# A change to a kernel

A Trainium2 kernel in raw Bass. Each change is traced through the code before it is run; then its result is given, and at the end why.

## The inputs

From the reference program:

~~~python
D_MODEL = 1024
BATCH = 1
SEQ = 256
DEPTH = 2
DEC_BATCH = 8
DEC_SEQ = 8
PAST_LEN = 1024
PAGE_SIZE = 128
D_MIX = D_MODEL
D_A = D_MIX // 2
H_A = 4
DV_A = D_A // H_A
DQK_A = DV_A // 2
D_B = D_MIX - D_A
H_B = 4
DK_B = D_B // H_B
DV_B = D_B // H_B
CONV_W = 4
CHUNK = 64
Q_BLOCK = 128
D_FF = 2816
N_EXPERTS = 8
TOP_K = 2
D_FF_E = 2816
ALPHA = (2 * DEPTH) ** 0.25
BETA_INIT = (8 * DEPTH) ** -0.25
LN_EPS = 1e-5
N_DENSE = (DEPTH + 1) // 2
N_MOE = DEPTH // 2
A_Q = 2 * H_A * DQK_A
A_K = 2 * H_A * DQK_A
A_V = H_A * DV_A
B_QKV = 3 * D_B
B_BETA = H_B
B_DECAY = H_B
B_GATE = D_B
D_IN = A_Q + A_K + A_V + B_QKV + B_BETA + B_DECAY + B_GATE
SPLIT_IDX = (A_Q, A_Q + A_K, A_Q + A_K + A_V, A_Q + A_K + A_V + B_QKV,
             A_Q + A_K + A_V + B_QKV + B_BETA, A_Q + A_K + A_V + B_QKV + B_BETA + B_DECAY)
kernel_name = 'hymba_diffattn_gdn_deepnorm_adaln_step'
~~~

The reference program's inputs, by name, type and shape:

~~~text
x_prompt: float32 [1, 256, 1024]
x_sample: float32 [8, 8, 1024]
cache_k: float32 [2, 80, 128, 4, 128]
cache_v: float32 [2, 80, 128, 4, 128]
state_conv: float32 [2, 8, 3, 1536]
state_delta: float32 [2, 8, 4, 128, 128]
page_table: int32 [8, 8]
c_prompt: float32 [1, 1024]
c_sample: float32 [8, 1024]
w_in: float32 [2, 1024, 3592]
w_out: float32 [2, 1024, 1024]
lam_params: float32 [2, 4, 64]
subln_a: float32 [2, 128]
conv_w: float32 [2, 4, 1536]
a_log: float32 [2, 4]
dt_bias: float32 [2, 4]
norm_b: float32 [2, 128]
ada_w: float32 [2, 1024, 6144]
ada_b: float32 [2, 6144]
ln1_g: float32 [2, 1024]
ln1_b: float32 [2, 1024]
ln2_g: float32 [2, 1024]
ln2_b: float32 [2, 1024]
dense_w_up: float32 [1, 1024, 5632]
dense_w_down: float32 [1, 2816, 1024]
moe_router: float32 [1, 1024, 8]
moe_router_b: float32 [1, 8]
moe_w_up: float32 [1, 8, 1024, 5632]
moe_w_down: float32 [1, 8, 2816, 1024]
~~~

## The kernel

This version passes the check below. Parts that the changes do not touch are left out, as marked.

~~~python
from contextlib import ExitStack
import math
import numpy as np
import concourse.bass as bass
from concourse import mybir
ALU = mybir.AluOpType
ACT = mybir.ActivationFunctionType
AX = mybir.AxisListType
F32 = mybir.dt.float32
I32 = mybir.dt.int32
P = 128
D = 1024
KT = D // P
SEQ = 256
NSEQ = 8
DSEQ = 8
NS = NSEQ * DSEQ
NTOK = SEQ + NS
DEPTH = 2
H = 4
DQK = 64
# ... lines 22 to 30 left out
PB = 3 + SEQ + NSEQ * (3 + DSEQ) + 1
# ... lines 32 to 37 left out
TILES = [(0, 128), (128, 128), (256, 64)]
# ... lines 39 to 55 left out
C_ID, C_TRI, C_TRIS, C_SAME, C_LEV = 0, 128, 256, 320, 384
# ... lines 57 to 61 left out
C_PAIR = C_GRP + 9
C_KQ = C_PAIR + 64
C_QV = C_KQ + 64
NC = C_QV + 8
# ... lines 66 to 73 left out
SMALL = [(32, 4), (64, 2), (128, 1)]
# ... lines 75 to 77 left out
def places(ci, cj):
    M = SMALL[cj][0]
# ... lines 80 to 134 left out
def trunk_kernel(nc, x_p, x_s, cache_k, cache_v, st_conv, st_delta, ptab, c_p, c_s, w_in, w_out, lam_p,
# ... lines 136 to 138 left out
    with ExitStack() as ctx:
# ... lines 140 to 143 left out
        ps = ctx.enter_context(nc.psum_tensor("ps", [P, 8, 512], F32))
        xT = sb("xT", [P, KT, NTOK])
        hT = sb("hT", [P, KT, NTOK])
# ... lines 147 to 149 left out
        pB = big[:, 12 * NTOK:].rearrange("p (f t) -> p f t", t=PB)
# ... lines 151 to 174 left out
        C = sb("C", [P, NC])
        onesm = sb("onesm", [P, P])
        mean1 = sb("mean1", [P, P])
        cols = sb("cols", [P, 4])
# ... lines 179 to 182 left out
        small = sb("small", [P, 128])
# ... lines 184 to 193 left out
        Sp = sb("Sp", [P, H, P])
# ... lines 195 to 210 left out
            return kring[:, n, :] if n < 4 else khome[:, n - 4, :]
        ptr = ptb[:, 0:4, :].rearrange("p a n -> p (a n)").rearrange("p (a n) -> p a n", a=2)
# ... lines 213 to 226 stand in the diff
        off[0] = 0
        hrow = cut(3 * D).rearrange("p (a n) -> p a n", a=3)
# ... lines 229 to 238 left out
        ident = C[:, C_ID:C_ID + P]
        tri = C[:, C_TRI:C_TRI + P]
        def c3(t, a):
            return t.rearrange("p (h t) -> p h t", h=H)[:, :, 0:a]
# ... lines 243 to 250 left out
        s_adE = sem("mod_rows")
# ... lines 252 to 315 left out
        s_S0 = sem("state_loaded")
        s_gG = sem("g_sums")
        s_gGc = sem("g_sums_copied")
        s_gE = sem("g_exp")
        s_gK = sem("g_kk_kq_k")
        s_gkd = sem("g_kdec")
        s_lm = sem("g_level_mask")
        s_g1 = sem("g_level_P")
        s_g1c = sem("g_level_P_copied")
        s_g2 = sem("g_level_Q")
        s_g2c = sem("g_level_updated")
        s_gR = sem("g_kS")
        s_gRc = sem("g_rT")
        s_gRt = sem("g_r_psum")
        s_gr = sem("g_r")
        s_gV = sem("g_vnew_psum")
        s_gv = sem("g_vnew")
        s_gO = sem("g_o_psum")
        s_gS = sem("g_state_psum")
        s_gSc = sem("g_state")
        s_gkm = sem("g_kdec_masked")
        s_kq = sem("g_kq_packed")
        s_kqS = sem("g_kq_states")
        s_kqc = sem("g_kq_states_copied")
        s_goa = sem("g_o_added")
        s_goq = sem("g_o_squared")
        s_gos = sem("g_o_summed")
        s_gor = sem("g_o_rstd")
        s_mB = sem("gdn_mixed")
# ... lines 345 to 388 left out
        def mods(l, half=0, gate=False):
# ... lines 390 to 543 left out
        def _(pool):
# ... lines 545 to 548 left out
            nc.gpsimd.memset(cols[:, 2:3], -0.5 * math.log(P)).then_inc(s_ones, 1)
            nc.gpsimd.memset(cols[:, 3:4], 1.0).then_inc(s_ones, 1)
# ... lines 551 to 557 left out
            for l in range(DEPTH):
                if l > 0:
                    pool.wait_ge(s_mB, 3 * l)
# ... lines 561 to 578 left out
                store(k_p[l, 0].rearrange("(a p) h d -> p a (h d)", p=P), kst[:, 0:2, :])
                store(k_s[l].rearrange("s t h d -> (s t) (h d)"), kst[0:NS, 2, :])
# ... lines 581 to 588 stand in the diff
                pool.wait_ge(s_gSc, 34 * l + 34)
                store(dl_s[l].rearrange("s h k v -> k s h v"), Ss)
# ... lines 591 to 597 left out
        def _(pe):
            mm, tr = nc.tensor.matmul, nc.tensor.transpose
# ... lines 600 to 615 left out
            def fill(n, b):
                for _ in range(n):
                    mm(ps[:, b, 0:P], onesm[:], mean1[:], start=True, stop=True)
# ... lines 619 to 698 left out
            def small_slot(ci, cj, j, i):
                M, G = SMALL[cj]
# ... lines 701 to 726 left out
            def turn_small(cj, c, i):
                M, G = SMALL[cj]
# ... lines 729 to 752 left out
            def down_small(cj, d, i):
                M, G = SMALL[cj]
# ... lines 755 to 831 left out
            def ada_rows(l, q, k, bank):
                pos = ada_pos(l, q, k)
                pe.wait_ge(*full(pos))
                for g in range(4):
                    m = mm(ps[32 * g:32 * g + 32, bank, :], siluC[:, k, :], ring[:, pos % RING, 512 * g:512 * (g + 1)],
                           start=(k == 0), stop=(k == KT - 1))
                m.then_inc(s_chunk, 1)
            def ada_turn(l, q, bank):
                pe.wait_ge(s_adE, 3 * l + q + 1)
                out = ps[:, bank, 0:144].rearrange("p (g t j) -> p g t j", g=4, t=4)
                for t in range(4):
                    m = mm(out[:, :, t, :], mrow[:, t * P:(t + 1) * P],
                           ident.rearrange("p (g j) -> p g j", g=4)[:, :, 0:9], start=True, stop=True)
                m.then_inc(s_adT, 1)
# ... lines 846 to 850 left out
            for l in range(DEPTH):
# ... lines 852 to 1030 left out
                def next_rows(ks):
                    if l == 0:
                        for k in ks:
                            ada_rows(1, 0, k, 6)
                fill(12, 7)
                pe.wait_ge(s_bt, l + 1)
# ... lines 1037 to 1045 stand in the diff
                    mm(ps[0:nt, 0, 4:8], same, gcol, start=True, stop=True)
                    for h in range(H):
                        mm(ps[:, 1, h * P:h * P + nt], gcol[:, h:h + 1].to_broadcast([nt, P]), triT, start=True, stop=True)
                    for h in range(H):
                        m = mm(ps[:, 2, h * P:h * P + nt], bcol[:, h:h + 1].to_broadcast([nt, P]), ident[0:nt, 0:nt],
                               start=True, stop=True)
                    m.then_inc(s_gG, 1)
                    kT = pB[:, 4:8, c0:c0 + nt]
                    qT = pB[:, 0:4, c0:c0 + nt]
                    for h in range(H):
                        mm(ps[0:nt, 3, h * P:h * P + nt], kT[:, h, :], kT[:, h, :], start=True, stop=True)
                    for h in range(H):
                        mm(ps[0:nt, 4, h * P:h * P + nt], kT[:, h, :], qT[:, h, :], start=True, stop=True)
                    for h in range(H):
# ... lines 1060 to 1100 stand in the diff
                            for h in range(H):
# ... lines 1102 to 1182 stand in the diff
                pe.wait_ge(s_gkd, 3 * l + 1)
# ... lines 1184 to 1199 stand in the diff
                for c in range(4):
                    w = take(POS_WO[l] + c)
# ... lines 1202 to 1236 left out
        def _(act):
# ... lines 1238 to 1248 left out
            def ln_mod(n, l, half):
# ... lines 1250 to 1252 left out
                for k in range(KT):
                    act.wait_ge(s_xn, 4 * n + k // 2 + 1)
                    A(hT[:, k, 0:SEQ], xc[:, k, 0:SEQ], ACT.Identity, scale=mod[:, l, 24 * half + 8 + k, 0:1],
                      bias=mod[:, l, 24 * half + k, 0:1]).then_inc(s_h, 1)
            def ln_post(n, l, half):
                ln_stats(n)
                for k in range(KT):
                    act.wait_ge(s_xn, 4 * n + k // 2 + 1)
                    c = 32 * half + 8 * l + k
                    A(xT[:, k, :], xc[:, k, :], ACT.Identity, scale=vecT[:, 2, c:c + 1],
                      bias=vecT[:, 2, c + 16:c + 17]).then_inc(s_lnin, 1)
# ... lines 1264 to 1276 left out
            def mod_rows(l, q, bank):
                act.wait_ge(s_chunk, ada_pos(l, q, KT - 1) + 1)
                if l or q:
                    act.wait_ge(s_adT, 3 * l + q)
                A(mrow, ps[:, bank, :], ACT.Copy).then_inc(s_adE, 1)
            ln_stats(0)
            for l in range(DEPTH):
# ... lines 1284 to 1333 left out
                for u in range(8):
# ... lines 1335 to 1337 left out
                    for m_ in range(2):
                        m = A(scb[:, u % 2, 512 * m_:512 * m_ + nk], scb[:, u % 2, 512 * m_:512 * m_ + nk], ACT.Exp,
                              bias=small[:, 100 + 4 * (u % 2) + m_:101 + 4 * (u % 2) + m_],
# ... lines 1341 to 1380 left out
                def rows_out(i, a):
                    act.wait_ge(s_sV, 2 * (NPAIR * l + i) + a + 1)
                    A(ob[:, a, :], ps[:, 7 - 2 * a, 0:P], ACT.Copy).then_inc(s_ob, 1)
                def turned_out(i):
                    act.wait_ge(s_oT, NPAIR * l + i + 1)
                    A(oA[:, :, bass.ds(SEQ + i * (2 * DSEQ), 2 * DSEQ)].rearrange("p h (a t) -> p h a t", a=2),
                      ps[:, 6, 0:64].rearrange("p (a h t) -> p h a t", a=2, h=H), ACT.Copy).then_inc(s_sO, 1)
# ... lines 1388 to 1412 left out
                def rinv_out(g):
                    act.wait_ge(s_os, H * l + g + 1)
# ... lines 1415 to 1485 stand in the diff
                    for j in range(UP):
                        act.wait_ge(s_chunk, pos + 2 * j + 1 + e * MLP_POS)
# ... lines 1488 to 1490 left out
                def pack(ci, cj, i):
                    N = places(ci, cj)[3]
                    for k in range(KT):
                        act.wait_ge(s_xeT, KT * i + k + 1)
                        A(XE[:, k, 0:N], ps[:, k, 0:N], ACT.Copy).then_inc(s_xe, 1)
# ... lines 1496 to 1506 left out
                def silu_small(cj, c, i):
                    M, G = SMALL[cj]
# ... lines 1509 to 1519 left out
                def turn_small(cj, c, i):
                    M, G = SMALL[cj]
# ... lines 1522 to 1572 left out
        def _(dve):
# ... lines 1574 to 1612 left out
            def mod_add(l, q, bank):
                dve.wait_ge(s_adT, 3 * l + q + 1)
                for h in range(2):
                    f = 16 * q + 8 * h
                    V.scalar_tensor_tensor(out=mod[:, l, f:f + 8, :], in0=ps[:, bank, 72 * h:72 * h + 72].rearrange("p (f j) -> p f j", j=9),
                                           scalar=1.0 if (q, h) in ((0, 1), (2, 0)) else 0.0,
                                           in1=vecT[:, 0, 48 * l + f:48 * l + f + 8].rearrange("p (f o) -> p f o", o=1).to_broadcast([P, 8, 9]),
                                           op0=ALU.add, op1=ALU.add).then_inc(s_modev, 1)
            ln(0)
            for l in range(DEPTH):
# ... lines 1623 to 1725 left out
                def pair(i):
# ... lines 1727 to 1734 left out
                    V.tensor_reduce(small[:, 108:109], scb[:, 0, :], AX.X, ALU.max, negate=True).then_inc(s_sM, 1)
# ... lines 1736 to 1755 left out
                V.memset(Sp[:], 0.0)
                def level_mask(T, v):
                    nt = TILES[T][1]
# ... lines 1759 to 1818 stand in the diff
                        link(V.tensor_tensor(c3(rT, nt), c3(ps[:, 1, :], nt), c3(Gb_, nt), ALU.mult))
                    link(V.tensor_tensor(c3(rT, nt), pB[:, 8:12, c0:c0 + nt], c3(rT, nt), ALU.subtract))
                    V.tensor_tensor(c3(rT, nt), c3(rT, nt), c3(bbs_, nt), ALU.mult).then_inc(s_gRc, 1)
                def prompt_state(T):
                    nt = P
                    dve.wait_ge(s_gS, 6 * l + T + 1)
# ... lines 1825 to 1838 stand in the diff
                    dve.wait_ge(s_gR, 3 * l + 3)
                    dve.wait_ge(s_gkd, 3 * l + 3)
# ... lines 1841 to 1851 stand in the diff
                            masked_keys(h + 2)
                def mix(T):
                    c0, nt = TILES[T]
                    dve.wait_ge(s_gor, 3 * l + T + 1)
                    g3 = sG[:, 0:H * nt].rearrange("p (h t) -> p h t", h=H)
                    link(V.tensor_tensor(c3(oG, nt), c3(oG, nt), g3, ALU.mult))
                    V.scalar_tensor_tensor(out=mixT[:, 4:8, c0:c0 + nt], in0=c3(oG, nt), scalar=vecT[:, 0, 98 + l:99 + l],
                                           in1=pA[:, 8:12, c0:c0 + nt], op0=ALU.mult, op1=ALU.mult).then_inc(s_mB, 1)
                prepare(0)
                prepare(1)
# ... lines 1862 to 1884 stand in the diff
                    dve.wait_ge(s_chunk, POS_WO[l] + c + 1)
# ... lines 1886 to 1924 left out
                def ff_small(cj, c, i):
                    M, G = SMALL[cj]
# ... lines 1927 to 1938 left out
                def rows(ci, cj, i):
                    M, G = SMALL[cj]
# ... lines 1941 to 2074 left out
~~~

## The check

Each version is built for the chip and then run in the instruction-level simulator with its race detector on. The run must end, and the outputs must be finite and agree with the reference within bounds. A version can fail by a data race, a semaphore race, a deadlock, NaN or inf, wrong values, a read of memory that it has not written, or a refusal by the build. The simulator fills memory that was never written with NaN and refuses most reads of bytes that still belong to an earlier tile.

## Change 1, to the kernel above

~~~diff
--- before.py
+++ after.py
@@ -213,14 +213,19 @@
         off[0] = 0
         Ss = cut(NSEQ * H * P).rearrange("p (s h v) -> p s h v", s=NSEQ, h=H)
         g4 = lambda: cut(512)
-        Gb_e, bbs, DT, LT, QK, LM, X, XT, PP, rT, rr, vn, kd, _, oG, sG = [g4() for _ in range(16)]
-        qd = hT[:, :, :].rearrange("p k t -> p (k t)")[:, 0:512]
+        Gb1, bbs1, DT, LT, QK1, X1, PP1, XT1, qd1, rT, rr, vn, kd1, s2, oG, sG = [g4() for _ in range(16)]
+        flat = hT[:, :, :].rearrange("p k t -> p (k t)")
+        qd0 = flat[:, 0:512]
+        Gb2, bbs2, QK2, XT2, qd2 = [flat[:, 512 + 256 * i:768 + 256 * i] for i in range(5)]
+        kd2, X2 = flat[:, 1792:2304], flat[:, 2304:2560]
+        LM2, PP2 = s2[:, 0:256], s2[:, 256:512]
+        LT2 = LT[:, 64:320]
         off[0] = 0
-        Gb_e1, bbs1, QK1, XT1, qd1, kd1, X1, PP1 = [g4() for _ in range(8)]
-        PREP = [(Gb_e, bbs, QK, XT, qd, kd, DT, LT, LM, X, PP), (Gb_e1, bbs1, QK1, XT1, qd1, kd1, rT, rr, vn, X1, PP1),
-                (Gb_e, bbs, QK, XT, qd, kd, DT, LT, LM, X, PP)]
-        LEVEL_BANKS = [(6, 7, 0), (1, 2, 3), (6, 7, 0)]
-        kdm = (DT, LT), (LM, X)
+        Gb0, bbs0, QK0, XT0, kd0, LM0, X0, PP0 = [g4() for _ in range(8)]
+        PREP = [(Gb0, bbs0, QK0, XT0, qd0, kd0, DT, LT, LM0, X0, PP0), (Gb1, bbs1, QK1, XT1, qd1, kd1, rT, rr, vn, X1, PP1),
+                (Gb2, bbs2, QK2, XT2, qd2, kd2, QK2, LT2, LM2, X2, PP2)]
+        LEVEL_BANKS = [(6, 7, 0), (1, 2, 3), (7, 5, 0)]
+        kdm = (DT, LT), (X1, PP1)
         base = NSEQ * H * P + 2 * 512
         kqp = region[:, base:base + H * 144].rearrange("p (h s j) -> p h s j", h=H, s=9)
         Rsb = region[:, base + 3 * 512:base + 5 * 512]
@@ -581,8 +586,7 @@
                 pool.wait_ge(s_tailc, l + 1)
                 store(cv_p[l, 0], rowb[0:3, :])
                 store(cv_s[l].rearrange("s r n -> (s r) n"), rowb[3:27, :])
-                pool.wait_ge(s_gor, 3 * l + 2)
-                pool.wait_ge(s_mB, 3 * l + 2)
+                pool.wait_ge(s_gSc, 34 * l + 1)
                 pool.dma_start(Ss, st_delta[l].rearrange("s h k v -> k s h v")).then_inc(s_S0, 16)
                 pool.wait_ge(s_gSc, 34 * l + 2)
                 store(dl_p[l, 0].rearrange("h k v -> k h v"), Sp[:])
@@ -1037,9 +1041,7 @@
                 pe.wait_ge(s_l2d, 4 * (l + 1))
                 def prepare(T):
                     c0, nt = TILES[T]
-                    smp = T == 2
-                    triT = C[0:nt, C_TRIS:C_TRIS + nt] if smp else tri
-                    same = C[0:nt, C_SAME:C_SAME + nt] if smp else onesm[:]
+                    triT, same = tri, onesm[:]
                     gcol = small[0:nt, 24 + 4 * T:28 + 4 * T]
                     bcol = small[0:nt, 36 + 4 * T:40 + 4 * T]
                     mm(ps[0:nt, 0, 0:4], triT, gcol, start=True, stop=True)
@@ -1060,41 +1062,34 @@
                         m = tr(ps[0:nt, 5, h * P:(h + 1) * P], kT[:, h, :], ident)
                     m.then_inc(s_gK, 1)
                 def levels(tiles):
-                    nt = TILES[tiles[0]][1]
-                    lev = 3 if tiles[0] == 2 else 7
-                    w = len(tiles)
-                    for v in range(lev):
+                    nt, w = P, len(tiles)
+                    for v in range(7):
                         for x, T in enumerate(tiles):
-                            i0 = 17 * l + (14 if T == 2 else 0) + w * v + x
+                            i0 = 17 * l + w * v + x
                             LM_, X_ = c3(PREP[T][8], nt), c3(PREP[T][9], nt)
                             if v == 0:
-                                X_ = ident.rearrange("p (o t) -> p o t", o=1).to_broadcast([P, H, P])[:, :, 0:nt]
-                            if T == 2:
-                                fill(2 if v else 9, 1 if v else 7)
-                            elif v == 0 and x == 1:
-                                fill(16, 7)
+                                X_ = ident.rearrange("p (o t) -> p o t", o=1).to_broadcast([P, H, P])
+                                if x == 1:
+                                    fill(16, 7)
                             pe.wait_ge(s_lm, i0 + 1)
                             if v == 0:
                                 pe.wait_ge(s_gE, 3 * l + T + 1)
                             else:
                                 pe.wait_ge(s_g2c, i0 - w + 1)
                             for h in range(H):
-                                m = mm(ps[0:nt, LEVEL_BANKS[T][0], h * P:h * P + nt], LM_[0:nt, h, :], X_[0:nt, h, :],
-                                       start=True, stop=True)
+                                m = mm(ps[:, LEVEL_BANKS[T][0], h * P:(h + 1) * P], LM_[:, h, :], X_[:, h, :], start=True, stop=True)
                             m.then_inc(s_g1, 1)
-                        if w == 2 and 1 <= v <= H:
+                        if 1 <= v <= H:
                             g = v - 1
                             pe.wait_ge(s_oq, H * l + g + 1)
                             if g >= 2:
                                 pe.wait_ge(s_or, H * l + g - 1)
                             mm(ps[:, 4 + g % 2, 0:NTOK], onesm[:], ctmp[:, g % 2, :], start=True, stop=True).then_inc(s_os, 1)
                         for x, T in enumerate(tiles if v else ()):
-                            i1 = 14 * l + (12 if T == 2 else 0) + w * (v - 1) + x
+                            i1 = 14 * l + w * (v - 1) + x
                             XT_, PP_ = c3(PREP[T][3], nt), c3(PREP[T][10], nt)
-                            if T == 2:
-                                fill(1, 1)
                             pe.wait_ge(s_g1c, i1 + 1)
-                            if v < lev - 1:
+                            if v < 6:
                                 for h in range(H):
                                     mm(ps[0:nt, LEVEL_BANKS[T][1], h * P:h * P + nt], XT_[0:nt, h, :], PP_[0:nt, h, :],
                                        start=True, stop=True)
@@ -1102,81 +1097,152 @@
                                 m = mm(ps[0:nt, LEVEL_BANKS[T][2], h * P:h * P + nt], PP_[0:nt, h, :], XT_[0:nt, h, :],
                                        start=True, stop=True)
                             m.then_inc(s_g2, 1)
-                def outputs(T):
+                nS, kS, qS = NS, pB[:, 4:8, SEQ:NTOK], pB[:, 0:4, SEQ:NTOK]
+                half = lambda b, h, n=NS: ps[0:n, b, h * NS:(h + 1) * NS]
+                def sample_gates():
+                    triT, same = C[0:NS, C_TRIS:C_TRIS + NS], C[0:NS, C_SAME:C_SAME + NS]
+                    mm(ps[0:NS, 5, 0:4], triT, small[0:NS, 32:36], start=True, stop=True)
+                    mm(ps[0:NS, 5, 4:8], same, small[0:NS, 32:36], start=True, stop=True)
+                    for h in range(H):
+                        mm(half(0, h, P), small[0:NS, 32 + h:33 + h].to_broadcast([NS, P]), triT, start=True, stop=True)
+                    for h in range(H):
+                        m = mm(half(0, H + h, P), small[0:NS, 44 + h:45 + h].to_broadcast([NS, P]), ident[0:NS, 0:NS], start=True, stop=True)
+                    m.then_inc(s_gG, 1)
+                def sample_products():
+                    for h in range(H):
+                        mm(half(7, h), kS[:, h, :], kS[:, h, :], start=True, stop=True)
+                    for h in range(H):
+                        mm(half(7, H + h), kS[:, h, :], qS[:, h, :], start=True, stop=True)
+                def sample_keys():
+                    pe.wait_ge(s_gGc, 3 * l + 3)
+                    for h in range(H):
+                        m = tr(ps[0:NS, 5, h * P:(h + 1) * P], kS[:, h, :], ident)
+                    m.then_inc(s_gK, 1)
+                def sample_level(v, which):
+                    i0, i1 = 17 * l + 14 + v, 14 * l + 12 + v - 1
+                    LM_, X_, XT_, PP_ = [c3(PREP[2][i], NS)[0:NS] for i in (8, 9, 3, 10)]
+                    if which == 1:
+                        if v == 0:
+                            X_ = ident.rearrange("p (o t) -> p o t", o=1).to_broadcast([P, H, P])[0:NS, :, 0:NS]
+                        pe.wait_ge(s_lm, i0 + 1)
+                        if v:
+                            pe.wait_ge(s_g2c, i0)
+                        for h in range(H):
+                            m = mm(ps[0:NS, 7, h * P:h * P + NS], LM_[:, h, :], X_[:, h, :], start=True, stop=True)
+                        m.then_inc(s_g1, 1)
+                        return
+                    pe.wait_ge(s_g1c, i1 + 1)
+                    if v < 2:
+                        for h in range(H):
+                            mm(ps[0:NS, 5, h * P:h * P + NS], XT_[:, h, :], PP_[:, h, :], start=True, stop=True)
+                    for h in range(H):
+                        m = mm(ps[0:NS, 0, h * P:h * P + NS], PP_[:, h, :], XT_[:, h, :], start=True, stop=True)
+                    m.then_inc(s_g2, 1)
+                def prompt_right(T):
                     c0, nt = TILES[T]
-                    n = 3 * l + T
-                    smp = T == 2
-                    Gb_, bbs_, QK_, XT_, qd_, kd_ = PREP[T][:6]
-                    kT = pB[:, 4:8, c0:c0 + nt]
-                    spare = 0
-                    rows_at = ((0, 1), (2,), (3,), (4,)) if T == 0 else ((5, 6), (7,), (), ())
-                    def between(j, n):
-                        if l == 0 and not smp:
-                            next_rows(rows_at[j])
-                            n = n if not rows_at[j] else 0
-                        fill(n, spare)
-                    if smp:
-                        fill(4, spare)
-                        pe.wait_ge(s_S0, 16 * (l + 1))
-                        pe.wait_ge(s_kq, l + 1)
-                        for h in range(H):
-                            for s in range(NSEQ):
-                                g = 32 * (s % 4)
-                                m = mm(ps[g:g + 32, 1 + s // 4, h * P:(h + 1) * P],
-                                       kqp[:, h, s:s + 2, :].rearrange("p s j -> p (s j)"), Ss[:, s, h, :], start=True, stop=True)
-                        m.then_inc(s_kqS, 1)
-                        fill(3, spare)
-                        pe.wait_ge(s_kqc, l + 1)
-                        for h in range(H):
-                            for b in range(2):
-                                m = mm(ps[:, 6, h * P + 64 * b:h * P + 64 * b + 64], Rsb[:, 512 * b + h * P:512 * b + (h + 1) * P],
-                                       C[:, C_KQ:C_KQ + 64], start=True, stop=True)
-                    else:
-                        if T == 1:
-                            pe.wait_ge(s_gSc, 34 * l + 1)
-                        for h in range(H):
-                            m = mm(ps[:, 1, h * P:h * P + nt], Sp[:, h, :], kT[:, h, :], start=True, stop=True)
+                    if T == 1:
+                        pe.wait_ge(s_gSc, 34 * l + 1)
+                    for h in range(H):
+                        m = mm(ps[:, 1, h * P:(h + 1) * P], Sp[:, h, :], pB[:, 4 + h, c0:c0 + nt], start=True, stop=True)
                     m.then_inc(s_gR, 1)
-                    if l == 0 and smp:
-                        ada_turn(1, 0, 7)
-                    between(0, 4 if smp else 7)
-                    pe.wait_ge(s_gRc, n + 1)
+                def turn_right(T):
+                    nt = TILES[T][1]
+                    pe.wait_ge(s_gRc, 3 * l + T + 1)
                     for h in range(H):
                         m = tr(ps[0:nt, 2, h * P:(h + 1) * P], c3(rT, nt)[:, h, :], ident)
                     m.then_inc(s_gRt, 1)
-                    between(1, 2)
-                    pe.wait_ge(s_gr, n + 1)
-                    for h in range(H):
-                        m = mm(ps[0:nt, 3, h * P:(h + 1) * P], c3(XT_, nt)[0:nt, h, :], c3(rr, P)[0:nt, h, :], start=True, stop=True)
+                def new_values(T):
+                    nt = TILES[T][1]
+                    pe.wait_ge(s_gr, 3 * l + T + 1)
+                    for h in range(H):
+                        m = mm(ps[0:nt, 3 if T == 2 else 1, h * P:(h + 1) * P], c3(PREP[T][3], nt)[0:nt, h, :], c3(rr, P)[0:nt, h, :],
+                               start=True, stop=True)
                     m.then_inc(s_gV, 1)
-                    between(2, 2)
+                def prompt_out(T):
+                    n = 3 * l + T
+                    QK_, qd_, kd_ = PREP[T][2], PREP[T][4], PREP[T][5]
                     pe.wait_ge(s_gv, n + 1)
-                    if not smp:
-                        pe.wait_ge(s_gkd, n + 1)
-                        for h in range(H):
-                            m = mm(ps[:, 5, h * P:(h + 1) * P], c3(kd_, P)[0:nt, h, :], c3(vn, P)[0:nt, h, :], start=True, stop=True)
+                    for h in range(H):
+                        m = mm(ps[:, 3, h * P:(h + 1) * P], c3(kd_, P)[:, h, :], c3(vn, P)[:, h, :], start=True, stop=True)
+                    m.then_inc(s_gS, 1)
+                    for h in range(H):
+                        mm(ps[:, 2, h * P:(h + 1) * P], c3(vn, P)[:, h, :], c3(QK_, P)[:, h, :], start=True, stop=False)
+                        m = mm(ps[:, 2, h * P:(h + 1) * P], Sp[:, h, :], c3(qd_, P)[:, h, :], start=False, stop=True)
+                    m.then_inc(s_gO, 1)
+                def norm_sum(T, b):
+                    n = H * TILES[T][1]
+                    pe.wait_ge(s_goq, 3 * l + T + 1)
+                    mm(ps[:, b, 0:n], onesm[:], sG[:, 0:n], start=True, stop=True).then_inc(s_gos, 1)
+                def meanwhile(ks, n):
+                    if l == 0:
+                        for k in ks:
+                            ada_rows(1, 0, k, 6)
+                    if l or not ks:
+                        fill(n, 6)
+                def all_outputs():
+                    prompt_right(0)
+                    sample_gates()
+                    meanwhile((0,), 2)
+                    turn_right(0)
+                    sample_products()
+                    new_values(0)
+                    sample_keys()
+                    meanwhile((1,), 2)
+                    prompt_out(0)
+                    meanwhile((2, 3), 7)
+                    prompt_right(1)
+                    norm_sum(0, 4)
+                    meanwhile((4,), 3)
+                    turn_right(1)
+                    meanwhile((5,), 2)
+                    new_values(1)
+                    meanwhile((6,), 3)
+                    prompt_out(1)
+                    pe.wait_ge(s_gE, 3 * l + 3)
+                    sample_level(0, 1)
+                    norm_sum(1, 4)
+                    sample_level(1, 1)
+                    pe.wait_ge(s_S0, 16 * (l + 1))
+                    pe.wait_ge(s_kq, l + 1)
+                    for h in range(H):
+                        for s in range(NSEQ):
+                            g = 32 * (s % 4)
+                            m = mm(ps[g:g + 32, 1 + s // 4, h * P:(h + 1) * P],
+                                   kqp[:, h, s:s + 2, :].rearrange("p s j -> p (s j)"), Ss[:, s, h, :], start=True, stop=True)
+                    m.then_inc(s_kqS, 1)
+                    sample_level(1, 2)
+                    meanwhile((7,), 3)
+                    pe.wait_ge(s_kqc, l + 1)
+                    pe.wait_ge(s_gSc, 34 * l + 2)
+                    for h in range(H):
+                        for b in range(2):
+                            m = mm(ps[:, 3, h * P + 64 * b:h * P + 64 * b + 64], Rsb[:, 512 * b + h * P:512 * b + (h + 1) * P],
+                                   C[:, C_KQ:C_KQ + 64], start=True, stop=True)
+                    m.then_inc(s_gR, 1)
+                    sample_level(2, 1)
+                    turn_right(2)
+                    sample_level(2, 2)
+                    if l == 0:
+                        ada_turn(1, 0, 7)
+                    new_values(2)
+                    fill(2, 1)
+                    n = 3 * l + 2
+                    pe.wait_ge(s_gv, n + 1)
+                    for h in range(H):
+                        m = mm(ps[:, 4, h * P:h * P + NS], c3(vn, P)[0:NS, h, :], c3(QK2, NS)[0:NS, h, :], start=True, stop=True)
+                    m.then_inc(s_gO, 1)
+                    for h in range(H):
+                        pe.wait_ge(s_gkm, H * l + h + 1)
+                        if h >= 2:
+                            pe.wait_ge(s_gSc, 34 * l + 2 + 8 * (h - 1))
+                        for s in range(NSEQ):
+                            m = mm(ps[:, (5, 2)[h % 2] + s // 4, (s % 4) * P:(s % 4 + 1) * P],
+                                   kdm[h % 2][s // 4][:, (s % 4) * P:(s % 4 + 1) * P],
+                                   c3(vn, P)[:, h, :], start=True, stop=True)
                         m.then_inc(s_gS, 1)
-                    for h in range(H):
-                        m = mm(ps[:, 4, h * P:h * P + nt], c3(vn, P)[0:nt, h, :], c3(QK_, nt)[0:nt, h, :], start=True, stop=smp)
-                        if not smp:
-                            m = mm(ps[:, 4, h * P:h * P + nt], Sp[:, h, :], c3(qd_, nt)[:, h, :], start=False, stop=True)
-                    m.then_inc(s_gO, 1)
-                    if smp:
-                        for h in range(H):
-                            pe.wait_ge(s_gkm, H * l + h + 1)
-                            if h >= 2:
-                                pe.wait_ge(s_gSc, 34 * l + 2 + 8 * (h - 1))
-                            for s in range(NSEQ):
-                                m = mm(ps[:, (5, 2)[h % 2] + s // 4, (s % 4) * P:(s % 4 + 1) * P],
-                                       kdm[h % 2][s // 4][:, (s % 4) * P:(s % 4 + 1) * P],
-                                       c3(vn, P)[:, h, :], start=True, stop=True)
-                            m.then_inc(s_gS, 1)
-                    if not smp:
-                        between(3, 4)
-                    elif l == 0:
+                    if l == 0:
                         pe.wait_ge(*mods(1))
-                    pe.wait_ge(s_goq, n + 1)
-                    mm(ps[:, 7, 0:H * nt], onesm[:], sG[:, 0:H * nt], start=True, stop=True).then_inc(s_gos, 1)
+                    norm_sum(2, 7)
                 prepare(0)
                 fill(20, 7)
                 pe.wait_ge(s_lm, 17 * l + 1)
@@ -1184,16 +1250,7 @@
                 prepare(1)
                 levels((0, 1))
                 pe.wait_ge(s_g2c, 17 * l + 14)
-                outputs(0)
-                outputs(1)
-                fill(14, 0)
-                pe.wait_ge(s_mB, 3 * l + 2)
-                if l == 0:
-                    pe.wait_ge(s_adE, 4)
-                prepare(2)
-                levels((2,))
-                pe.wait_ge(s_g2c, 17 * l + 17)
-                outputs(2)
+                all_outputs()
                 fill(10, 0)
                 pe.wait_ge(s_mB, 3 * (l + 1))
                 pe.wait_ge(s_mA, H * (l + 1))
@@ -1415,71 +1472,95 @@
                     if g >= 2:
                         act.wait_ge(s_mA, H * l + g - 1)
                     rinv(rstd[:, g % 2, :], ps[:, 4 + g % 2, 0:NTOK], 1.0 / P, None, (s_or, H * l + g)).then_inc(s_or, 1)
-                def prepare(T):
+                def decays(T):
                     c0, nt = TILES[T]
                     n = 3 * l + T
-                    Gb_, kd_, DT_ = PREP[T][0], PREP[T][5], PREP[T][6]
+                    Gb_, DT_ = PREP[T][0], PREP[T][6]
+                    G = c3(ps[:, 1, :], nt) if T < 2 else ps[:, 0, 0:256].rearrange("p (h t) -> p h t", h=H)
                     act.wait_ge(s_gG, n + 1)
                     act.wait_ge(s_gGc, n + 1)
-                    link(A(c3(Gb_, nt), c3(ps[:, 1, :], nt), ACT.Exp))
+                    link(A(c3(Gb_, nt), G, ACT.Exp))
                     link(A(c3(DT_, nt)[0:nt], c3(DT_, nt)[0:nt], ACT.Exp))
                     A(small[0:nt, 120:124], small[0:nt, 120:124], ACT.Exp).then_inc(s_gE, 1)
+                def decayed_keys(T):
+                    nt = TILES[T][1]
+                    n = 3 * l + T
                     act.wait_ge(s_gE, n + 1)
                     act.wait_ge(s_gK, n + 1)
                     for h in range(H):
-                        m = A(c3(kd_, P)[0:nt, h, :], ps[0:nt, 5, h * P:(h + 1) * P], ACT.Copy, scale=small[0:nt, 120 + h:121 + h])
+                        m = A(c3(PREP[T][5], P)[0:nt, h, :], ps[0:nt, 5, h * P:(h + 1) * P], ACT.Copy, scale=small[0:nt, 120 + h:121 + h])
                     m.then_inc(s_gkd, 1)
+                def prepare(T):
+                    decays(T)
+                    decayed_keys(T)
                 def levels(tiles):
-                    nt = TILES[tiles[0]][1]
-                    for v in range(1, 3 if tiles[0] == 2 else 7):
+                    for v in range(1, 7):
                         for x, T in enumerate(tiles):
-                            i0 = 17 * l + (14 if T == 2 else 0) + len(tiles) * v + x
-                            act.wait_ge(s_g1, i0 + 1)
-                            A(c3(PREP[T][10], nt)[0:nt], c3(ps[0:nt, LEVEL_BANKS[T][0], :], nt), ACT.Copy).then_inc(s_g1c, 1)
-                        if tiles[0] == 0 and 1 <= v <= H:
+                            act.wait_ge(s_g1, 17 * l + 2 * v + x + 1)
+                            A(PREP[T][10], ps[:, LEVEL_BANKS[T][0], :], ACT.Copy).then_inc(s_g1c, 1)
+                        if 1 <= v <= H:
                             rinv_out(v - 1)
                             if v + 1 < H:
                                 square_out(v + 1)
-                def outputs(T):
-                    c0, nt = TILES[T]
+                def sample_level(v):
+                    act.wait_ge(s_g1, 17 * l + 14 + v + 1)
+                    A(c3(PP2, NS)[0:NS], c3(ps[0:NS, 7, :], NS), ACT.Copy).then_inc(s_g1c, 1)
+                def right_rows(T):
+                    nt = TILES[T][1]
+                    act.wait_ge(s_gRt, 3 * l + T + 1)
+                    if T == 2:
+                        act.wait_ge(s_kq, l + 1)
+                        A(c3(qd2, nt).rearrange("p h (b n) -> p h b n", b=2),
+                          ps[:, 3, :].rearrange("p (h b q n) -> p h b q n", h=H, b=2, q=2)[:, :, :, 1, :], ACT.Copy)
+                    A(rr[0:nt, :], ps[0:nt, 2, :], ACT.Copy).then_inc(s_gr, 1)
+                def value_rows(T):
+                    nt = TILES[T][1]
+                    act.wait_ge(s_gV, 3 * l + T + 1)
+                    A(vn[0:nt, :], ps[0:nt, 3 if T == 2 else 1, :], ACT.Copy).then_inc(s_gv, 1)
+                def out_squares(T):
+                    nt = TILES[T][1]
                     n = 3 * l + T
-                    smp = T == 2
-                    if smp:
-                        act.wait_ge(s_kqS, l + 1)
-                        act.wait_ge(s_g2c, 17 * l + 17)
-                        A(Rsb, ps[:, 1:3, :].rearrange("p b n -> p (b n)"), ACT.Copy).then_inc(s_kqc, 1)
-                    act.wait_ge(s_gRt, n + 1)
-                    if smp:
-                        act.wait_ge(s_kq, l + 1)
-                        A(c3(qd, nt).rearrange("p h (b n) -> p h b n", b=2),
-                          ps[:, 6, :].rearrange("p (h b q n) -> p h b q n", h=H, b=2, q=2)[:, :, :, 1, :], ACT.Copy)
-                    A(rr[0:nt, :], ps[0:nt, 2, :], ACT.Copy).then_inc(s_gr, 1)
-                    act.wait_ge(s_gV, n + 1)
-                    A(vn[0:nt, :], ps[0:nt, 3, :], ACT.Copy).then_inc(s_gv, 1)
                     if T > 0:
                         act.wait_ge(s_mB, n)
-                    if smp:
+                    if T == 2:
                         act.wait_ge(s_goa, l + 1)
                     else:
                         act.wait_ge(s_gO, n + 1)
-                        link(A(c3(oG, nt), c3(ps[:, 4, :], nt), ACT.Copy))
+                        link(A(oG, ps[:, 2, :], ACT.Copy))
                     A(sG[:, 0:H * nt].rearrange("p (h t) -> p h t", h=H), c3(oG, nt), ACT.Square).then_inc(s_goq, 1)
-                    act.wait_ge(s_gos, n + 1)
-                    link(A(sG[:, 0:H * nt], ps[:, 7, 0:H * nt], ACT.Ln, scale=1.0 / P, bias=cols[:, 1:2]))
-                    A(sG[:, 0:H * nt], sG[:, 0:H * nt], ACT.Exp, scale=-0.5).then_inc(s_gor, 1)
+                def out_rstd(T):
+                    n = H * TILES[T][1]
+                    act.wait_ge(s_gos, 3 * l + T + 1)
+                    link(A(sG[:, 0:n], ps[:, 7 if T == 2 else 4, 0:n], ACT.Ln, scale=1.0 / P, bias=cols[:, 1:2]))
+                    A(sG[:, 0:n], sG[:, 0:n], ACT.Exp, scale=-0.5).then_inc(s_gor, 1)
+                def all_outputs():
+                    right_rows(0)
+                    value_rows(0)
+                    decays(2)
+                    out_squares(0)
+                    decayed_keys(2)
+                    out_rstd(0)
+                    right_rows(1)
+                    value_rows(1)
+                    out_squares(1)
+                    sample_level(1)
+                    out_rstd(1)
+                    act.wait_ge(s_kqS, l + 1)
+                    A(Rsb, ps[:, 1:3, :].rearrange("p b n -> p (b n)"), ACT.Copy).then_inc(s_kqc, 1)
+                    if l == 0:
+                        mod_rows(1, 0, 6)
+                    sample_level(2)
+                    right_rows(2)
+                    value_rows(2)
+                    out_squares(2)
+                    out_rstd(2)
                 prepare(0)
                 prepare(1)
                 square_out(0)
                 square_out(1)
                 levels((0, 1))
                 act.wait_ge(s_mA, H * (l + 1))
-                outputs(0)
-                outputs(1)
-                if l == 0:
-                    mod_rows(1, 0, 6)
-                prepare(2)
-                levels((2,))
-                outputs(2)
+                all_outputs()
                 ln_post(4 * l + 1, l, 0)
                 ln_mod(4 * l + 2, l, 1)
                 def silu(pos, e, n0, n, first):
@@ -1759,60 +1840,75 @@
                     lm = C[0:nt, C_LEV + v * P:C_LEV + v * P + nt].rearrange("p (o t) -> p o t", o=1).to_broadcast([nt, H, nt])
                     V.tensor_tensor(c3(PREP[T][8], nt)[0:nt], c3(PREP[T][7], nt)[0:nt], lm, ALU.mult).then_inc(s_lm, 1)
                 def prepare(T):
+                    decay_sums(T)
+                    first_masks(T)
+                def decay_sums(T):
+                    c0, nt = TILES[T]
+                    n = 3 * l + T
+                    bbs_, DT_ = PREP[T][1], PREP[T][6]
+                    sums, G, bb = ps[0:nt, 0, 0:8], ps[:, 1, :], c3(ps[:, 2, :], nt)
+                    if T == 2:
+                        sums, G, bb = ps[0:nt, 5, 0:8], ps[:, 0, :], ps[:, 0, 256:512].rearrange("p (h t) -> p h t", h=H)
+                    w = nt if T == 2 else P
+                    dve.wait_ge(s_gG, n + 1)
+                    if T > 0:
+                        dve.wait_ge(s_gkd, n)
+                    link(V.tensor_copy(small[0:nt, 112:120], sums))
+                    V.tensor_copy(c3(bbs_, nt), bb)
+                    for h in range(H):
+                        V.tensor_scalar(c3(DT_, nt)[0:nt, h, :], G[0:nt, h * w:h * w + nt], small[0:nt, 112 + h:113 + h], 0.0,
+                                        ALU.subtract, ALU.min)
+                    V.tensor_tensor(small[0:nt, 120:124], small[0:nt, 116:120], small[0:nt, 112:116], ALU.subtract).then_inc(s_gGc, 1)
+                def first_masks(T):
                     c0, nt = TILES[T]
                     n = 3 * l + T
                     Gb_, bbs_, QK_, XT_, qd_, kd_, DT_, LT_, LM_, X_, PP_ = PREP[T]
                     mask = (C[0:nt, C_TRIS:C_TRIS + nt] if T == 2 else tri).rearrange("p (o t) -> p o t", o=1).to_broadcast([nt, H, nt])
-                    dve.wait_ge(s_gG, n + 1)
-                    if T > 0:
-                        dve.wait_ge(s_gkd, n)
-                    link(V.tensor_copy(small[0:nt, 112:120], ps[0:nt, 0, 0:8]))
-                    V.tensor_copy(c3(bbs_, nt), c3(ps[:, 2, :], nt))
-                    for h in range(H):
-                        V.tensor_scalar(c3(DT_, nt)[0:nt, h, :], ps[0:nt, 1, h * P:h * P + nt], small[0:nt, 112 + h:113 + h], 0.0,
-                                        ALU.subtract, ALU.min)
-                    V.tensor_tensor(small[0:nt, 120:124], small[0:nt, 116:120], small[0:nt, 112:116], ALU.subtract).then_inc(s_gGc, 1)
+                    KK, KQ = c3(ps[0:nt, 3, :], nt), c3(ps[0:nt, 4, :], nt)
+                    if T == 2:
+                        KK, KQ = [ps[0:nt, 7, 256 * i:256 * i + 256].rearrange("p (h t) -> p h t", h=H) for i in range(2)]
                     dve.wait_ge(s_gE, n + 1)
                     V.tensor_tensor(c3(qd_, nt), pB[:, 0:4, c0:c0 + nt], c3(Gb_, nt), ALU.mult)
                     link(V.tensor_tensor(c3(DT_, nt)[0:nt], c3(DT_, nt)[0:nt], mask, ALU.mult))
                     dve.wait_ge(s_gK, n + 1)
-                    V.tensor_tensor(c3(QK_, nt)[0:nt], c3(ps[0:nt, 4, :], nt), c3(DT_, nt)[0:nt], ALU.mult)
-                    link(V.tensor_tensor(c3(LT_, nt)[0:nt], c3(ps[0:nt, 3, :], nt), c3(DT_, nt)[0:nt], ALU.mult))
+                    link(V.tensor_tensor(c3(LT_, nt)[0:nt], KK, c3(DT_, nt)[0:nt], ALU.mult))
+                    V.tensor_tensor(c3(QK_, nt)[0:nt], KQ, c3(DT_, nt)[0:nt], ALU.mult)
                     idb = ident[0:nt, 0:nt].rearrange("p (o t) -> p o t", o=1).to_broadcast([nt, H, nt])
                     link(V.tensor_tensor(c3(LT_, nt)[0:nt], c3(LT_, nt)[0:nt], c3(bbs_, nt)[0:nt], ALU.mult))
                     level_mask(T, 0)
                     dve.wait_ge(s_lm, 17 * l + (15 if T == 2 else T + 1))
                     V.tensor_tensor(c3(XT_, nt)[0:nt], idb, c3(LM_, nt)[0:nt], ALU.subtract)
+                def level_update(T, v, lev, i0, i1):
+                    nt = TILES[T][1]
+                    X_, XT_ = c3(PREP[T][9], nt)[0:nt], c3(PREP[T][3], nt)[0:nt]
+                    if v == 0:
+                        idb = ident[0:nt, 0:nt].rearrange("p (o t) -> p o t", o=1).to_broadcast([nt, H, nt])
+                        dve.wait_ge(s_g1, i0 + 1)
+                        V.tensor_tensor(X_, idb, c3(ps[0:nt, LEVEL_BANKS[T][0], :], nt), ALU.subtract).then_inc(s_g2c, 1)
+                        dve.wait_ge(s_g2c, i0 + 1)
+                        level_mask(T, 1)
+                        return
+                    if v + 1 < lev:
+                        dve.wait_ge(s_g1c, i1 + 1)
+                        level_mask(T, v + 1)
+                    dve.wait_ge(s_g2, i1 + 1)
+                    if v + 1 < lev:
+                        V.tensor_tensor(X_, X_, c3(ps[0:nt, LEVEL_BANKS[T][1], :], nt), ALU.subtract)
+                    V.tensor_tensor(XT_, XT_, c3(ps[0:nt, LEVEL_BANKS[T][2], :], nt), ALU.subtract).then_inc(s_g2c, 1)
                 def levels(tiles):
-                    nt = TILES[tiles[0]][1]
-                    lev = 3 if tiles[0] == 2 else 7
-                    for v in range(lev):
+                    for v in range(7):
                         for x, T in enumerate(tiles):
-                            i0 = 17 * l + (14 if T == 2 else 0) + len(tiles) * v + x
-                            i1 = 14 * l + (12 if T == 2 else 0) + len(tiles) * (v - 1) + x
-                            X_, XT_ = c3(PREP[T][9], nt)[0:nt], c3(PREP[T][3], nt)[0:nt]
-                            if v == 0:
-                                idb = ident[0:nt, 0:nt].rearrange("p (o t) -> p o t", o=1).to_broadcast([nt, H, nt])
-                                dve.wait_ge(s_g1, i0 + 1)
-                                V.tensor_tensor(X_, idb, c3(ps[0:nt, LEVEL_BANKS[T][0], :], nt), ALU.subtract).then_inc(s_g2c, 1)
-                                dve.wait_ge(s_g2c, i0 + 1)
-                                level_mask(T, 1)
-                                continue
-                            if v + 1 < lev:
-                                dve.wait_ge(s_g1c, i1 + 1)
-                                level_mask(T, v + 1)
-                            dve.wait_ge(s_g2, i1 + 1)
-                            if v + 1 < lev:
-                                V.tensor_tensor(X_, X_, c3(ps[0:nt, LEVEL_BANKS[T][1], :], nt), ALU.subtract)
-                            V.tensor_tensor(XT_, XT_, c3(ps[0:nt, LEVEL_BANKS[T][2], :], nt), ALU.subtract).then_inc(s_g2c, 1)
-                        if tiles[0] == 0 and 2 <= v <= H + 1:
+                            level_update(T, v, 7, 17 * l + 2 * v + x, 14 * l + 2 * (v - 1) + x)
+                        if 2 <= v <= H + 1:
                             mix_out(v - 2)
+                def sample_level(v):
+                    level_update(2, v, 3, 17 * l + 14 + v, 14 * l + 12 + v - 1)
                 def right_side(T):
                     c0, nt = TILES[T]
                     Gb_, bbs_ = PREP[T][:2]
                     dve.wait_ge(s_gR, 3 * l + T + 1)
                     if T == 2:
-                        kS = ps[:, 6, :].rearrange("p (h b q n) -> p h b q n", h=H, b=2, q=2)[:, :, :, 0, :]
+                        kS = ps[:, 3, :].rearrange("p (h b q n) -> p h b q n", h=H, b=2, q=2)[:, :, :, 0, :]
                         halves = lambda t: t.rearrange("p h (b n) -> p h b n", b=2)
                         link(V.tensor_tensor(halves(c3(rT, nt)), kS, halves(c3(Gb_, nt)), ALU.mult))
                     else:
@@ -1825,14 +1921,14 @@
                     dve.wait_ge(s_gO, 3 * l + T + 1)
                     for h in range(H):
                         m = V.scalar_tensor_tensor(out=Sp[:, h, :], in0=Sp[:, h, :], scalar=c3(PREP[T][0], nt)[:, h, nt - 1:nt],
-                                                   in1=ps[:, 5, h * P:(h + 1) * P], op0=ALU.mult, op1=ALU.add)
+                                                   in1=ps[:, 3, h * P:(h + 1) * P], op0=ALU.mult, op1=ALU.add)
                     m.then_inc(s_gSc, 1)
                 def sample_states():
                     nt = NS
                     def masked_keys(h):
                         for half in range(2):
                             m = V.tensor_tensor(kdm[h % 2][half].rearrange("p (s k) -> p s k", s=4),
-                                                c3(kd, P)[:, h:h + 1, :].to_broadcast([P, 4, P]),
+                                                c3(kd2, P)[:, h:h + 1, :].to_broadcast([P, 4, P]),
                                                 C[:, C_SEQM + 4 * half:C_SEQM + 4 * half + 4].rearrange("p (s o) -> p s o", o=1).to_broadcast([P, 4, P]),
                                                 ALU.mult)
                         m.then_inc(s_gkm, 1)
@@ -1841,11 +1937,13 @@
                     masked_keys(0)
                     masked_keys(1)
                     dve.wait_ge(s_gO, 3 * l + 3)
-                    V.tensor_tensor(c3(oG, nt), c3(ps[:, 4, :], nt), c3(qd, nt), ALU.add).then_inc(s_goa, 1)
+                    V.tensor_tensor(c3(oG, nt), c3(ps[:, 4, :], nt), c3(qd2, nt), ALU.add).then_inc(s_goa, 1)
+                    if l == 0:
+                        mod_add(1, 0, 7)
                     for h in range(H):
                         dve.wait_ge(s_gS, 6 * l + 3 + h)
                         for s in range(NSEQ):
-                            V.scalar_tensor_tensor(out=Ss[:, s, h, :], in0=Ss[:, s, h, :], scalar=c3(Gb_e, nt)[:, h, 8 * s + 7:8 * s + 8],
+                            V.scalar_tensor_tensor(out=Ss[:, s, h, :], in0=Ss[:, s, h, :], scalar=c3(Gb2, nt)[:, h, 8 * s + 7:8 * s + 8],
                                                    in1=ps[:, (5, 2)[h % 2] + s // 4, (s % 4) * P:(s % 4 + 1) * P], op0=ALU.mult, op1=ALU.add
                                                    ).then_inc(s_gSc, 1)
                         if h + 2 < H:
@@ -1862,23 +1960,24 @@
                 dve.wait_ge(s_out, 16 * (8 * l + 6))
                 levels((0, 1))
                 right_side(0)
+                decay_sums(2)
                 prompt_state(0)
                 right_side(1)
-                mix(0)
-                prompt_state(1)
-                mix(1)
-                prepare(2)
-                levels((2,))
+                first_masks(2)
                 kT = pB[:, 4:8, SEQ:NTOK]
-                dve.wait_ge(s_g2c, 17 * l + 17)
+                dve.wait_ge(s_g2c, 17 * l + 14)
                 V.memset(kqp[:, :, NSEQ:NSEQ + 1, :], 0.0)
                 for h in range(H):
                     V.tensor_copy(kqp[:, h, 0:NSEQ, 0:8], kT[:, h, :].rearrange("p (s t) -> p s t", t=DSEQ))
-                    m = V.tensor_copy(kqp[:, h, 0:NSEQ, 8:16], c3(qd, NS)[:, h, :].rearrange("p (s t) -> p s t", t=DSEQ))
+                    m = V.tensor_copy(kqp[:, h, 0:NSEQ, 8:16], c3(qd2, NS)[:, h, :].rearrange("p (s t) -> p s t", t=DSEQ))
                 m.then_inc(s_kq, 1)
-                if l == 0:
-                    mod_add(1, 0, 7)
+                mix(0)
+                sample_level(0)
+                prompt_state(1)
+                sample_level(1)
+                mix(1)
                 right_side(2)
+                sample_level(2)
                 sample_states()
                 mix(2)
                 for c in range(4):
~~~

### Trace

1. Hunks in order.
- Buffers: PREP gets three separate sets. Set 0 lies over `Ss`. Set 1 follows `Ss`. Set 2 lies in `hT` columns 512:2560, plus `s2` and `LT[:, 64:320]`. LEVEL_BANKS[2] becomes (7, 5, 0); `kdm[1]` becomes (X1, PP1).
- Pool: the `Ss` load waits for `s_gSc` 34l+1 instead of `s_gor` and `s_mB`.
- PE: `prepare` and `levels` serve only the prompt; sample pieces and `all_outputs` interleave; `prepare(2)`, `levels((2,))` and their waits go.
- ACT: `decays`, `decayed_keys`, `sample_level`, `right_rows`, `value_rows`, `out_squares`, `out_rstd`, in a new order.
- DVE: `decay_sums`, `first_masks`, `level_update`, and a new order; `mod_add(1, 0, 7)` moves into `sample_states`.

2. Layout. `Ss` takes 0:4096, and set 0 is 8*512 = 4096 columns, the same bytes. From 4096 the sixteen cuts put DT at index 2, LT at 3, X1 at 5, PP1 at 6 and s2 at 13. `base` is 4096+1024, so `kqp` (576 columns) covers DT and LT[0:64], and LT2 starts at 64. `Rsb` covers indices 5 and 6, X1 and PP1. The `hT` pieces end at 2560 = 8*320. All sizes fit. Whether a left-out buffer also aliases these bytes cannot be read here.

3. Can the early `Ss` load hit set 0 in use? `prompt_state(0)` waits `s_gS` and `s_gO`. PE's last reads of kd0, QK0 and XT0 precede those increments, and DVE's last Gb0 read is the instruction that increments `s_gSc`. The load is ordered.

4. Are rows 64:128 of kd2 NaN? `masked_keys` reads `c3(kd2, P)` on all 128 partitions, while `decayed_keys(2)` writes 0:64. The other rows hold what `hT` held. `ln_mod` writes `hT[:, k, 0:SEQ]` on every partition; the writer of the sample columns is in left-out lines. `C_SEQM` is what turns the unused rows to zero, also left out. Printed lines show no fault. vn rows 64:128 hold finite T=1 values.

5. QK2 serves as DT_ for T=2. LT2 is computed first inside `link(...)`, then QK2 is rewritten in place elementwise. LT2 has consumed DT before the rewrite, so this order is right.

6. Early outputs, l=0. PE `prompt_right(0)` uses bank 1. `sample_gates` uses banks 5 and 0, freed by `s_g2c` ≥ 14 and by ACT's later `s_g1c` increments after its last `rinv_out`. `decay_sums(2)` waits `s_gG` 3 and `s_gkd` 2. `sample_keys` waits `s_gGc` 3 before it overwrites bank 5. ACT's `decays(2)` also waits `s_gGc` 3, so DVE and ACT do not read bank 0 together. `new_values(0)` writes bank 1 after `s_gr` 1, which follows DVE's read through `s_gRc` 1. `prompt_out(0)` writes bank 3, free since the levels, and bank 2 after `s_gv` 1.

7. Tile 1. `prompt_right(1)` waits `s_gSc` 1. `norm_sum(0, 4)` waits `s_goq` 1, which follows ACT's bank 2 read, so `turn_right(1)` may write bank 2. `out_squares(1)` waits `s_mB` 1 from `mix(0)`, which needs `s_gor` 1 from `out_rstd(0)`, already issued on ACT. DVE reaches `mix(0)` after `first_masks(2)`, whose `s_gE` 3 and `s_gK` 3 come from earlier steps. No cycle appears.

8. Sample counts, l=0. `s_lm` goes 15, 16, 17, and PE waits 14+v+1. `s_g1` for v=0,1,2 is 15, 16, 17. `s_g2c` for v=0 is 15, and `sample_level(1, 1)` waits 15; v=1 gives 16, and `sample_level(2, 1)` waits 16. `s_g1c` and `s_g2` reach 13 and 14, matching i1+1. ACT issues `sample_level(1)` before `out_rstd(1)` and PE issues `norm_sum(1, 4)` before `sample_level(1, 1)`; its `s_goq` 2 came from `out_squares(1)` earlier on ACT. This chain finishes.

9. Banks later. kqS writes banks 1 and 2 after `s_goq` 2. The right side writes bank 3 after `s_gSc` 2. v=1 writes bank 5 after ACT's keys copy, ordered by `s_g1c` 13. v=2 writes bank 0 after DVE's v=1 read, because `sample_level(2, 1)` waited `s_g2c` 16. `ada_turn` writes bank 7 after `s_g1c` 14. Bank 6 is read by `mod_rows` on ACT before `s_gv` 3, so the state matmuls may write it.

10. The removed waits: PE lost `pe.wait_ge(s_g2c, 17 * l + 17)`, which stood before `outputs(2)`. Who now orders the last XT2 update before its read? The PE tail is `sample_level(2, 1)`, `turn_right(2)`, `sample_level(2, 2)`, `ada_turn` if l == 0, `new_values(2)`. The last multiplies with `c3(PREP[T][3], nt)[0:nt, h, :]`, which is XT2. Its only wait is `pe.wait_ge(s_gr, 3 * l + T + 1)`, value 3.

11. The writer is DVE. After `right_side(2)` comes `sample_level(2)`: `dve.wait_ge(s_g2, i1 + 1)` at 14, then `V.tensor_tensor(XT_, XT_, c3(ps[0:nt, LEVEL_BANKS[T][2], :], nt), ALU.subtract).then_inc(s_g2c, 1)`, making 17. It can start only after PE's `sample_level(2, 2)`, the group just before `new_values(2)` apart from `ada_turn`.

12. Could `s_gr` 3 carry that order? ACT `right_rows(2)` waits `s_gRt` 3 and `s_kq` 1. `s_gRt` 3 comes from `turn_right(2)`, which waits `s_gRc` 3 from `right_side(2)`, before DVE's final update. ACT's `sample_level(2)` waits `s_g1` 17, also before it. Could `ada_turn(1, 0, 7)` carry it? It waits `s_adE` 4, from `mod_rows`, earlier on ACT. At l=1 even that is absent. No increment after the XT2 write reaches PE before the read.

13. Size of the window: once `s_g2` is 14, DVE reads bank 0 and rewrites XT2 in SBUF while PE, with `s_gr` possibly already at 3, loads the same columns 1280:1536. The Trainium skill's overview states that engines run independently and synchronise only through semaphores, so engine speed gives no order. If PE wins, the values are also the inverse before its last level.

14. The rest: `kdm[0]` and `kdm[1]` are overwritten after `s_gR` 3, which follows PE's reads of `kqp` and `Rsb`. `norm_sum(2, 7)` at l=0 waits `mods(1)`, which lies after `mod_add`. The later wait on `s_gkm` does order XT2's writer, but after `new_values(2)`.

15. Forecast: deadlock and count suspicions close, and banks are handed over properly. The XT2 read in `new_values(2)` has no ordering with DVE's last `s_g2c` update on any schedule, in both layers, and the race detector should report it before any output is compared. Wrong values would be its consequence, ranked second.

Verdict before the run: it fails with a data race (chance of passing: 4 in 100).

### Result

The version failed with a data race.

~~~text
RaceCondition: Single-core race (core 0)
READ(hT) without proper synchronization with prior op WRITE(hT) which is DVE instruction #356, but this READ is only synchronized with DVE instructions through #355.
Prior Instruction I-37751 : DVE TensorTensor wait:S[g_level_Q]>=14 out=[dt.float32@hT_set+1280:[[2560, 64], [1, 256]]] in=[dt.float32@hT_set+1280:[[2560, 64], [1, 256]], dt.float32@ps_set:[[4096, 64], [128, 4], [1, 64]]] op=AluOpType.subtract  update:S[g_level_updated]++1
Current Instruction I-4634 :  PE Matmult wait:S[g_r]>=3 out=[dt.float32@ps_set+1536:[[4096, 64], [1, 128]]] in=[dt.float32@region_set+9216:[[12512, 64], [1, 128]], dt.float32@hT_set+1280:[[2560, 64], [1, 64]]] start_tensor_calc=True stop_tensor_calc=True tile_size=(64, 64) tile_position=(0, 0) 
~~~

## Trying a fix

Steps 10 to 13 found this fault. PE Matmult I-4634, behind `s_gr` 3, is `new_values(2)` reading XT2 at hT+1280. DVE I-37751, behind `s_g2` 14, is its last update, raising `s_g2c` to 17l+17. Restoring that wait in `new_values` for T=2 suffices.

~~~diff
--- before.py
+++ after.py
@@ -1155,4 +1155,6 @@
                     nt = TILES[T][1]
                     pe.wait_ge(s_gr, 3 * l + T + 1)
+                    if T == 2:
+                        pe.wait_ge(s_g2c, 17 * l + 17)
                     for h in range(H):
                         m = mm(ps[0:nt, 3 if T == 2 else 1, h * P:(h + 1) * P], c3(PREP[T][3], nt)[0:nt, h, :], c3(rr, P)[0:nt, h, :],
~~~

The wait counts 14 prompt updates and three sample updates per layer, so XT2 is finished before PE reads it. DVE's third update needs `s_g2` 14l+14, which PE raises in `sample_level(2, 2)` before the new wait, so no cycle forms. Tiles 0 and 1 are untouched. The remaining risk is a second fault behind this one, such as a left-out reader or writer of hT, or non-finite unused rows of kd2. Chance of passing: 86 in 100.

The patched version passed the check.

The pass confirms that the missing order was the only fault the check finds; the patched version was not run on a chip. The patch cures it: the added wait rests on the increment carried by the writing instruction. It gives up only the overlap of `new_values(2)` with the last XT2 update, which was never safe. The same wait could stand in `all_outputs`, directly before `new_values(2)`.

## Why change 1 failed

The deciding rule is that engines synchronise only through semaphores. The Trainium skill's architecture overview states it and calls unsynchronised access to the same memory a real hazard. Before the change, `levels((2,))`, the wait for the last level's update and `outputs(2)` stood in that order on PE, so XT was finished before its use. A chip could read the XT before its last level, or a mixture; not run.

The trace in hindsight. Steps 10 to 12 decided it. Step 2 left possible aliases open, and step 4 left the rows of kd2 and `C_SEQM` open, both on left-out lines. The pass of the patched version settles them for the simulator, together with the count, bank and deadlock checks of steps 6 to 9. Wrong values as a consequence, in steps 13 and 15, were not observed, since the race detector stopped the run first. No second fault showed.

To carry over. When a loop is split and interleaved with its consumer, take each wait that stood between them and find, for the final write of each buffer read, an increment carried by that write or, for a compute write, by a later compute instruction or drain of its engine, that the reader still waits on before its read, directly or through a chain of other engines' waits.
